# A change to a kernel

A Trainium2 kernel in Tile. Each change is traced through the code before it is run; then its result is given, and at the end why.

## The inputs

From the reference program:

~~~python
D_MODEL = 1024
BATCH = 1
SEQ = 1024
DEPTH = 1
MIX_WIDTH = D_MODEL
RWKV_WIDTH = MIX_WIDTH // 2
RWKV_HEAD = 64
RWKV_HEADS = RWKV_WIDTH // RWKV_HEAD
DECAY_LORA = 64
ICLR_LORA = 64
VMIX_LORA = 32
MLA_WIDTH = MIX_WIDTH - RWKV_WIDTH
MLA_V_HEAD = 64
MLA_HEADS = MLA_WIDTH // MLA_V_HEAD
MLA_NOPE = 64
MLA_ROPE = 32
Q_LORA = 384
KV_LORA = 256
ROPE_THETA = 10000.0
Q_BLOCK = 128
NORM_EPS = 1e-6
GN_EPS = 64e-5
SHIFT_WIDTH = 3 * RWKV_WIDTH + DECAY_LORA + ICLR_LORA
O_GR = SHIFT_WIDTH
O_CQ = O_GR + RWKV_WIDTH
O_CKV = O_CQ + Q_LORA
O_KR = O_CKV + KV_LORA
O_GM = O_KR + MLA_ROPE
IN_WIDTH = O_GM + MLA_WIDTH
kernel_name = 'hymba_rwkv7_mla_adaln_block'
_first_inputs = setup_inputs
~~~

The reference program's inputs, by name, type and shape:

~~~text
x: float32 [1, 1024, 1024]
c: float32 [1, 1024]
positions: int32 [1, 1024]
norm_g: float32 [1, 1024]
w_ada: float32 [1, 1024, 3072]
b_ada: float32 [1, 3072]
w_in: float32 [1, 1024, 3360]
w_vmix_down: float32 [0, 1024, 32]
mu_shift: float32 [1, 1664]
mu_vmix: float32 [0, 32]
w0: float32 [1, 512]
w_decay_up: float32 [1, 64, 512]
a0: float32 [1, 512]
w_iclr_up: float32 [1, 64, 512]
v0: float32 [0, 512]
w_vmix_up: float32 [0, 32, 512]
k_k: float32 [1, 512]
k_a: float32 [1, 512]
r_k: float32 [1, 8, 64]
lnx_w: float32 [1, 512]
lnx_b: float32 [1, 512]
q_norm_g: float32 [1, 384]
kv_norm_g: float32 [1, 256]
w_uq: float32 [1, 384, 768]
w_ukv: float32 [1, 256, 1024]
w_out: float32 [1, 1024, 1024]
final_g: float32 [1024]
~~~

## The kernel

This version passes the check below. Parts that the changes do not touch are left out, as marked.

~~~python
import math
from contextlib import ExitStack, contextmanager
import numpy as np
import concourse.bass as bass
import concourse.tile as tile
from concourse import mybir
from concourse._compat import with_exitstack
F32 = mybir.dt.float32
F32R = mybir.dt.float32r
BF16 = mybir.dt.bfloat16
I32 = mybir.dt.int32
AF = mybir.ActivationFunctionType
ALU = mybir.AluOpType
AX = mybir.AxisListType
PSUM = bass.MemoryType.PSUM
DRAM = bass.MemoryType.DRAM
P = 128
S = 1024
D = 1024
NK = D // P
HALF = 512
H = 8
NP = 4
RW = 512
C = 64
# ... lines 26 to 28 left out
O_CQ = 2176
O_CKV = 2560
O_KR = 2816
O_GM = 2848
EPS = 1e-6
# ... lines 34 to 51 stand in the diff
         ("inv", 1), ("sgn", 1), ("hs_a", 1), ("hs_b", 1), ("ones", 1), ("pw", 1)]
_COL = {}
for _n, _k in _COLS:
    _COL[_n] = sum(k for _, k in _COLS[: len(_COL)])
NCOL = sum(k for _, k in _COLS)
# ... lines 57 to 62 left out
def hymba_kernel(ctx: ExitStack, tc: tile.TileContext, x, pos, cols, cst, winit, w_ada, b_gate, w_in, w_lora, w0,
                 w_uqn, w_uqr, w_k, w_v, w_out, final_g, out, dbg=None):
    nc = tc.nc
    V, A, G, T, SY = nc.vector, nc.scalar, nc.gpsimd, nc.tensor, nc.sync
    def tap(name, ap):
        if dbg is not None and name in dbg:
            SY.dma_start(dbg[name], ap)
    def pool(stack, name, bufs=1, **kw):
        if kw.get("space") is not DRAM:
            kw["reuse_waits"] = "tile"
        return stack.enter_context(tc.tile_pool(name=name, bufs=bufs, **kw))
    const = pool(ctx, "const")
    dram = pool(ctx, "dram", space=DRAM)
# ... lines 76 to 79 left out
    def col(name, i=0):
        return colt[:, _COL[name] + i: _COL[name] + i + 1]
# ... lines 82 to 90 left out
    d_cos = dram.tile([P, S], F32, name="d_cos")
    d_sin = dram.tile([P, S], F32, name="d_sin")
    d_gate = dram.tile([1, D], F32, name="d_gate")
    d_bv = [dram.tile([P, S], F32, name=f"d_bv{p}") for p in range(NP)]
    d_y = [dram.tile([P, S], F32, name=f"d_y{p}") for p in range(NP)]
# ... lines 96 to 105 stand in the diff
    hTh = [hpool.tile([P, S], F32R, name=f"hTh{k}") for k in range(NK)]
    hTl = [hpool.tile([P, S], F32R, name=f"hTl{k}") for k in range(NK)]
    w_in_r = w_in.rearrange("(k p) n -> p k n", p=P)
    def load_w(c0, m, dst=wpool, nb=4):
        parts = []
        for q in range(2):
            ks = slice(q * 4, q * 4 + 4)
            raw = wpool.tile([P, 4, P], F32, tag="wraw", name="wraw", bufs=WRAW)
            hi = dst.tile([P, 4, P], F32R, tag="whi", name="whi", bufs=nb - 1)
            lo = dst.tile([P, 4, P], F32R, tag="wlo", name="wlo", bufs=nb - 1)
            SY.dma_start(raw[:, :, :m], w_in_r[:, ks, c0:c0 + m])
            A.copy(hi[:, :, :m], raw[:, :, :m])
            G.tensor_tensor(lo[:, :, :m], raw[:, :, :m], hi[:, :, :m].bitcast(F32), ALU.subtract)
            parts.append((hi, lo))
        return parts
    def mm3(ps, m, w, hsl, k, first, last):
        hi, lo = w[k // 4]
        a, b = hTh[k][:, hsl], hTl[k][:, hsl]
# ... lines 124 to 131 stand in the diff
    a0h = lwp.tile([P, 4], F32, name="a0h")
    V.tensor_scalar(a0h[:], colt[:, _COL["a0"]:_COL["a0"] + 4], 0.5, None, ALU.mult)
    kah = lwp.tile([P, 4], F32, name="kah")
    V.tensor_scalar(kah[:], colt[:, _COL["k_a"]:_COL["k_a"] + 4], 0.5, None, ALU.mult)
    kam = lwp.tile([P, 4], F32, name="kam")
# ... lines 137 to 145 stand in the diff
    def evac_shift(ti, dest):
        carry = []
        def f(h, ps):
            if dest is None:
                o = etile("pst")
            else:
                o = rkvp.tile([P, HALF], F32, tag="v" if dest[1] == "v" else "kr", name=f"rkv_{dest}_{h}",
# ... lines 153 to 175 left out
    csil = const.tile([P, 8], F32, name="csil")
    A.activation(csil[:], cc, AF.Tanh, scale=0.5)
    V.scalar_tensor_tensor(csil[:], csil[:], 1.0, cc, ALU.add, ALU.mult)
    V.tensor_scalar(csil[:], csil[:], 0.5, None, ALU.mult)
    w_ada_r = w_ada.rearrange("(e p) n -> p e n", p=P)
# ... lines 181 to 194 stand in the diff
        ws = [load_w(c0, P, *a) for (c0, _), a in zip(GROUP, ((), (), (st, 3)))]
        for i in range(8):
            junk = st.tile([P, D], F32, tag="junk", name="junk")
            ss = st.tile([P, 1], F32, tag="ss", name="ss", bufs=8)
            A.activation(junk[:], xt[i][:], AF.Square, accum_out=ss[:])
# ... lines 200 to 215 stand in the diff
            sc = st.tile([P, 2], F32, tag="sc", name="sc", bufs=2)
            V.tensor_scalar(sc[:, 0:1], mp[:, 0:1], col("b_shift", kt), None, ALU.add)
            V.tensor_scalar(sc[:, 1:2], mp[:, 1:2], bs1[:, kt:kt + 1], col("norm_g", kt), ALU.add, ALU.mult)
            for h in range(2):
                hs = slice(h * HALF, (h + 1) * HALF)
                tp = psA.tile([P, HALF], F32, tag="rp", name="tp")
# ... lines 222 to 229 left out
        for m in range(3):
            for h in range(2):
                GROUP[m][1](h, acc[m][h])
    for k in range(NK):
        tap(f"hT{k}", hTh[k][:].bitcast(F32))
    tap("LW", LW[:])
# ... lines 236 to 242 stand in the diff
                        evac(h, ps)
                    yield
        return lambda: load_w(c0, m), steps
    def shift_tile(p, nm):
        ti = {"r": 0, "k": 4, "v": 8}[nm] + p
        return proj(ti * P, P, evac_shift(ti, (p, nm)))
    def latent(which, c0, n, base):
        def ev(i):
            def f(h, ps):
                cr = etile("craw")
                A.copy(cr[:], ps[:])
# ... lines 254 to 260 stand in the diff
                if i == 0:
                    V.tensor_copy(r, sp[:])
                else:
                    V.tensor_tensor(r, r, sp[:], ALU.add)
                if i == n - 1:
                    V.tensor_scalar(r, r, 1.0 / (n * P), EPS, ALU.mult, ALU.add)
                    G.tensor_tensor(r, r, col("pw").to_broadcast([P, 4]), ALU.pow)
            return f
        return [proj(c0 + i * P, P, ev(i)) for i in range(n)]
    def tables():
        lim = 3.1415925
        for h in range(2):
# ... lines 273 to 280 left out
            V.tensor_scalar(nn[:], nn[:], 12582912.0, None, ALU.subtract)
            for part in (6.25, 0.033203125, 2 * math.pi - 6.25 - 0.033203125):
                V.scalar_tensor_tensor(ang[:], nn[:], -part, ang[:], ALU.mult, ALU.add)
            V.tensor_scalar(ang[:], ang[:], lim, -lim, ALU.min, ALU.max)
            V.scalar_tensor_tensor(nn[:], ang[:], -1.0, ang[:], ALU.mult, ALU.max)
            A.activation(nn[:], nn[:], AF.Sin, scale=-1.0, bias=hpi[:])
# ... lines 287 to 300 stand in the diff
            G.memset(t[a:a + 32, :, 0:32], 0.0)
    def t2(nm, shape=(P, 8, C)):
        return tm.tile(list(shape), F32, tag="t2", name=nm, bufs=5)
    def flat(t):
        return t[:].rearrange("p c t -> p (c t)")
    def prep(un):
        p, h = un["p"], un["h"]
        hs = slice(h * HALF, (h + 1) * HALF)
# ... lines 309 to 317 left out
        ps = psA.tile([P, 4, P], F32, tag="rp", name="zps")
# ... lines 319 to 325 left out
        ps = psA.tile([P, HALF], F32, tag="rp", name="nps")
# ... lines 327 to 333 left out
        ps = psA.tile([P, HALF], F32, tag="rp", name="aps")
# ... lines 335 to 342 left out
        ps = psA.tile([P, 8, C], F32, tag="rp", name="cps")
# ... lines 344 to 350 left out
        eL = ch.tile([P, 8], F32, tag="eL", name="eL", bufs=4)
        G.tensor_copy(eL[:], E[:, :, C])
        yield
        ps = psA.tile([P, HALF], F32, tag="rp", name="kps")
        for i in range(4):
            T.transpose(ps[:, i * P:(i + 1) * P], sq[:, i * P:(i + 1) * P], ident)
# ... lines 357 to 363 stand in the diff
            G.tensor_tensor(kb[rows, :, 1 - s, :], kw[rows], Ei[rows], ALU.mult)
        V.scalar_tensor_tensor(flat(kw), r[:], col("r_k", p), flat(kw), ALU.mult, ALU.mult)
        yield
        V.tensor_tensor(rq[:, :, 0, :], kn[:], E[:, :, 0:C], ALU.mult)
        V.scalar_tensor_tensor(kn[:], ta[:], 1.0, kn[:], ALU.add, ALU.mult)
# ... lines 369 to 371 left out
        ps = psA.tile([P, HALF], F32, tag="rp", name="bps")
        T.matmul(ps[:], lhsT=cs("blk"), rhs=flat(kw), start=True, stop=True)
        v = rkv.pop((p, "v", h))
        bv = t2("bv0", (P, HALF))
        V.tensor_tensor(bv[:], ps[:], v[:], ALU.mult)
        SY.dma_start(d_bv[p][:, hs], bv[:])
        un.update(eL=eL, rq=rq, kb=kb, v=v, GA=[[None, None], [None, None]])
        yield
    def products(un, q, s):
        p, h, kb, rq = un["p"], un["h"], un["kb"], un["rq"]
        ps = psA.tile([P, 4, P], F32, tag="rp", name="gps")
        rows = slice(s * 64, s * 64 + 64)
        for i in range(4):
            c = q * 4 + i
# ... lines 386 to 392 stand in the diff
        for b in range(2):
# ... lines 394 to 401 stand in the diff
        for c in range(8):
            T.transpose(ps[:, c, :], un["kb"][rows, c, :, :].rearrange("p a t -> p (a t)"), ident[rows, rows])
        A.activation(un["KB"][:, s], ps[:], AF.Copy, scale=col("hs_b" if s else "hs_a"))
    def turn_v(un, q):
        qs = slice(q * 4, q * 4 + 4)
        ps = psA.tile([64, 4, P], F32, tag="rt", name="vps")
        for i in range(4):
            c = q * 4 + i
            T.transpose(ps[:, i, :], un["v"][:, c * C:(c + 1) * C], ident)
        A.copy(un["ST"][64:128, qs, 0, :], ps[:, :, 0:64])
# ... lines 412 to 423 stand in the diff
            V.tensor_tensor(t, W[:, 0:n, u:u + 1].to_broadcast([P, n, m]),
                            N[:, u:u + 1, u + 1:32].to_broadcast([P, n, m]), ALU.mult)
            V.tensor_tensor(W[:, 0:n, u + 1:32], W[:, 0:n, u + 1:32], t, ALU.subtract)
        d = d_w[i][:].rearrange("n (i q) t -> q n i t", q=4)
        for q in range(4):
            SY.dma_start(d[q], W[q * 32:(q + 1) * 32])
    def fetch(un):
# ... lines 431 to 438 stand in the diff
            SY.dma_start(TT[a + 32:a + 64, :, 32:64], dw[s, 1])
            SY.dma_start(TT[a:a + 32, :, 0:32], dw[s, 0])
            V.transpose(flat(T1)[a:a + 32], flat(W1)[a:a + 32])
    def tmat(un):
        GA, TT, T1 = un["GA"], un["TT"], un["T1"]
        ps = psA.tile([P, 8, 32], F32, tag="rt", name="y1ps")
        for c in range(8):
            for s in range(2):
# ... lines 447 to 453 stand in the diff
        ps = psA.tile([P, 8, 32], F32, tag="rt", name="y2ps")
        for c in range(8):
            for s in range(2):
                a = s * 64
                T.matmul(ps[a:a + 32, c, :], lhsT=Y1[a + 32:a + 64, c, :], rhs=TT[a + 32:a + 64, c, 32:64],
# ... lines 459 to 469 left out
    def chain(un, nxt):
        p, h = un["p"], un["h"]
        ST, GA, TT, KB, rq, eL = (un[n] for n in ("ST", "GA", "TT", "KB", "rq", "eL"))
        lo, hi = slice(0, 64), slice(64, 128)
        rows = (lo, hi)
# ... lines 475 to 479 left out
        for c in range(8):
# ... lines 481 to 486 left out
            last = c == 7 and nxt is None
# ... lines 488 to 503 left out
            if not last:
                for s in range(2):
                    T.matmul(ps[rows[s], 2, :], lhsT=KB[:, s, c, :], rhs=UV[:, s, :], start=True, stop=True)
                dst, cn = (ST, c + 1) if c < 7 else (nxt["ST"], 0)
                with quick():
                    for s in range(2):
                        V.scalar_tensor_tensor(dst[rows[s], cn, s, :], ps[rows[s], 2, :], eL[rows[s], c:c + 1],
                                               Sd[rows[s]], ALU.mult, ALU.add)
            for s in range(2):
                T.matmul(Y[rows[s], c, :], lhsT=GA[s][c // 4][:, c % 4, C:2 * C], rhs=UV[:, s, :],
                         start=True, stop=False)
                T.matmul(Y[rows[s], c, :], lhsT=rq[rows[s], c, 1, :], rhs=ST[rows[s], c, s, :], start=False, stop=True)
            yield
# ... lines 517 to 532 stand in the diff
        G.tensor_tensor(ys[:], ys[:], s2[:, :, None].to_broadcast([P, 8, C]), ALU.mult)
# ... lines 534 to 540 stand in the diff
                rows = slice(s * 64, s * 64 + 64)
# ... lines 542 to 552 stand in the diff
        yield
    def gate_r(p):
        return proj(O_GR + p * P, P, evac_gate(d_gr[p]))
    def gate_m(p):
        return proj(O_GM + p * P, P, evac_gate(d_gm[p]))
    st2 = ExitStack()
    lat = {}
    def split_to(hi, lo, src, hi_eng="act", lo_eng="dve"):
        if hi_eng == "act":
            A.copy(hi, src)
        else:
            G.tensor_scalar(hi, src, 1.0, 1.0, ALU.mult, ALU.mult)
        (V if lo_eng == "dve" else G).tensor_tensor(lo, src, hi.bitcast(F32), ALU.subtract)
    def load_c(which, n, base, nm):
        chi = [cpool.tile([P, S], F32R, name=f"{nm}h{i}") for i in range(n)]
        clo = [cpool.tile([P, S], F32R, name=f"{nm}l{i}") for i in range(n)]
# ... lines 569 to 575 stand in the diff
                    V.tensor_scalar(dg[:, js], ident, rs[1][:, h * 4 + i:h * 4 + i + 1], None, ALU.mult)
                    T.matmul(ps[:, js], lhsT=col("ones").to_broadcast([P, P]), rhs=dg[:, js], start=True, stop=True)
            for i in range(n):
                t = etile("cr")
                SY.dma_start(t[:], d_c[base + i][:, hs])
                if which:
                    V.tensor_tensor(t[:], t[:], ps[:], ALU.mult)
                split_to(chi[i][:, hs], clo[i][:, hs], t[:])
        return chi, clo
    def load_up(w, g, n, c0, m, tag, raws, his, bufs=1):
        hi = his.tile([P, n, m], F32R, tag=tag + "h", name=tag + "h", bufs=bufs)
        lo = his.tile([P, n, m], F32R, tag=tag + "l", name=tag + "l", bufs=bufs)
        for k in range(n):
            raw = raws(tag + "r")[:, :m]
            SY.dma_start(raw, w[k * P:(k + 1) * P, c0:c0 + m])
            G.tensor_scalar(raw, raw, col(g, k), 1.0, ALU.mult, ALU.mult)
            split_to(hi[:, k], lo[:, k], raw)
        return hi, lo
    def up(ps, n, w, c0, m, ct, hs):
        hi, lo = w
        chi, clo = ct
        for k in range(n):
# ... lines 598 to 615 stand in the diff
                    T.matmul(ps[:], lhsT=ckv[0][k][:, ts_], rhs=wv[1][:, k, :], start=False, stop=False)
                    T.matmul(ps[:], lhsT=ckv[1][k][:, ts_], rhs=wv[0][:, k, :], start=False, stop=k == 1)
                    if k == 0:
                        yield
# ... lines 620 to 642 stand in the diff
        def put(j, f):
            at_.setdefault(j, []).append(f)
        if n < 8:
            g = prep(units[n])
            for j in PREP:
                put(j, lambda g=g: next(g, None))
# ... lines 649 to 651 left out
        if 1 <= n < 9:
            un = units[n - 1]
            put(0, lambda: alloc_b(un))
            put(1, lambda: fetch(un))
            for j, (f, a) in zip(TURN, ((turn_kb, 0), (turn_kb, 1), (turn_v, 0), (turn_v, 1))):
                put(j, lambda f=f, a=a: f(un, a))
            g2 = tmat(un)
            for j in TMAT:
                put(j, lambda g2=g2: next(g2, None))
        if 3 <= n < 11:
            g3 = post(units[n - 3])
# ... lines 663 to 668 stand in the diff
        at_ = after(n)
        rec = chain(units[n - 2], units[n - 1] if n % 2 == 0 else None) if 2 <= n < 10 else None
        for j in range(STEPS[n]):
            if rec is not None:
# ... lines 673 to 678 stand in the diff
                debt -= 1
# ... lines 680 to 792 stand in the diff
        for a in range(0, n, HALF):
            e = min(n, a + HALF)
            lastp = e == n
            T.matmul(sp[:, a:e], lhsT=qh[:, qs], rhs=kh[:, a:e], start=True, stop=False)
            T.matmul(sp[:, a:e], lhsT=qh[:, qs], rhs=kl[:, a:e], start=False, stop=False)
            T.matmul(sp[:, a:e], lhsT=ql[:, qs], rhs=kh[:, a:e], start=False, stop=not lastp)
            if lastp:
                T.matmul(sp[:, n - P:n], lhsT=identb[:], rhs=causb[:], start=False, stop=True)
# ... lines 801 to 807 stand in the diff
        G.tensor_scalar(pr[:, 0:n], pr[:, 0:n], sm[:], 1.0, ALU.mult, ALU.mult)
        return pr
    def turn(hp, s, i, pr):
        g, b = i // 2, i % 2
        if b == 0:
            PTs[hp, s, g] = [[at.tile([P, 4, 256], F32R, tag=f"PT{w}", name=f"PT{w}", bufs=3) for w in "hl"]
                             for _ in range(0, i + 2, 4)]
        bs = slice(b * P, (b + 1) * P)
        for j0 in range(0, i + 1, 4):
            m = min(4, i + 1 - j0)
            th, tl = PTs[hp, s, g][j0 // 4]
            tp = psB.tile([P, 4, P], F32, tag="tp", name="tp", bufs=2)
            for j in range(m):
                T.transpose(tp[:, j, :], pr[:, (j0 + j) * P:(j0 + j + 1) * P], ident)
            A.copy(th[:, 0:m, bs], tp[:, 0:m])
            V.tensor_tensor(tl[:, 0:m, bs], tp[:, 0:m], th[:, 0:m, bs].bitcast(F32), ALU.subtract)
    def mix(hp, s, g):
# ... lines 825 to 831 stand in the diff
            lw = Vt[:, j, hp, s, :, :].rearrange("p a d -> p (a d)")
            T.matmul(op[:, a:256], lhsT=lw, rhs=th[:, j % 4, a:256], start=j == 0, stop=False)
            T.matmul(op[:, a:256], lhsT=lw, rhs=tl[:, j % 4, a:256], start=False, stop=j == nj - 1)
# ... lines 835 to 841 stand in the diff
    def attend(hp):
        SY.dma_start(yg[hp][:], d_gm[hp][:])
        for s in range(2):
            for i in range(8):
                queue.append((hp, s, i, scores(hp, s, i)))
                if len(queue) > AHEAD:
                    drain()
    def drain():
        hp, s, i, pr = queue.pop(0)
        turn(hp, s, i, pr)
# ... lines 852 to 869 stand in the diff
    psC = pool(ctx, "psC", 8, space=PSUM)
    gb = o1.tile([P, D], F32, name="gb")
    SY.dma_start(gb[:], d_gate[:].to_broadcast([P, D]))
    fg = o1.tile([P, D], F32, name="fg")
    SY.dma_start(fg[:], final_g.to_broadcast([P, D]))
    yh = [o1.tile([P, S], F32R, name=f"yh{k}") for k in range(8)]
    yl = [o1.tile([P, S], F32R, name=f"yl{k}") for k in range(8)]
    wo = {}
    for n in range(2):
        for k in range(8):
# ... lines 880 to 888 left out
            raw = o1.tile([P, HALF], F32, tag="wor", name="wor", bufs=2)
            SY.dma_start(raw[:], w_out[k * P:(k + 1) * P, n * HALF:(n + 1) * HALF])
            G.tensor_tensor(raw[:], raw[:], gb[:, n * HALF:(n + 1) * HALF], ALU.mult)
            hi = o1.tile([P, HALF], F32R, tag="woh", name="woh", bufs=10)
            lo = o1.tile([P, HALF], F32R, tag="wol", name="wol", bufs=10)
            split_to(hi[:], lo[:], raw[:])
            wo[n, k] = (hi, lo)
    def omm(ps, n, k, i, first, last):
        ts_ = slice(i * P, (i + 1) * P)
        hi, lo = wo[n, k]
        T.matmul(ps, lhsT=yh[k][:, ts_], rhs=hi[:], start=first, stop=False)
        T.matmul(ps, lhsT=yh[k][:, ts_], rhs=lo[:], start=False, stop=False)
        T.matmul(ps, lhsT=yl[k][:, ts_], rhs=hi[:], start=False, stop=last)
# ... lines 902 to 912 left out
        ps = psC.tile([P, HALF], F32, tag="po", name="po")
# ... lines 914 to 924 left out
def _layout(inputs):
# ... lines 926 to 931 left out
        return np.repeat(v.reshape(H, 1, 64), 2, axis=1).reshape(-1)
    ada = f["b_ada"][0]
    parts = {
# ... lines 935 to 940 left out
    parts["inv"] = np.tile(inv.astype(np.float32), 8)
    parts["sgn"] = np.tile(np.repeat(np.array([-1.0, 1.0], np.float32), 16), 4)
# ... lines 943 to 984 left out
~~~

## The check

Each version is built for the chip and then run in the instruction-level simulator with its race detector on. The run must end, and the outputs must be finite and agree with the reference within bounds. A version can fail by a data race, a semaphore race, a deadlock, NaN or inf, wrong values, a read of memory that it has not written, or a refusal by the build. The simulator fills memory that was never written with NaN and refuses most reads of bytes that still belong to an earlier tile. Tile gives a tile its slot at its first write; tiles of one tag take their slots in the order in which the code first writes them, while other ready work may be reordered; a deadlock over slots is found when the kernel is built.

## Change 1, to the kernel above

~~~diff
--- before.py
+++ after.py
@@ -34,18 +34,18 @@
 GN_EPS = 64e-5
 KAPPA = math.exp(-0.5)
 PRIO = 3000
-QUICK = 300
+QUICK = 30
 BKR = 6
 BV = 4
-NGA = 10
-AHEAD = 2
+CB = {"GA": 10, "rq": 3, "KB": 2, "ST": 2, "N": 1}
+AHEAD = 3
 WRAW = 2
 PREP = (0, 1, 2, 3, 4, 5, 7)
 PROD = (8, 9, 13, 14)
 TURN = (2, 3, 4, 5)
 TMAT = (11, 13)
 STEPS = (16, 16, 24, 24, 24, 24, 24, 24, 24, 24, 9)
-RATE = (2.3, 2.3, 1.6, 1.6, 1.6, 1.6, 1.6, 1.6, 1.8, 2.0, 1.0)
+RATE = (2.3, 2.3, 2, 2, 2, 2, 2, 2, 1.7, 0.7, 1)
 SCALE = 96 ** -0.5
 _COLS = [("c", 8), ("norm_g", 8), ("b_shift", 8), ("b_scale", 8), ("mu", 13), ("a0", 4), ("k_k", 4),
          ("k_a", 4), ("r_k", 4), ("lnx_w", 8), ("lnx_b", 8), ("q_g", 3), ("kv_g", 2),
@@ -96,10 +96,12 @@
     d_gr = [dram.tile([P, S], F32, name=f"d_gr{p}") for p in range(NP)]
     d_gm = [dram.tile([P, S], F32, name=f"d_gm{p}") for p in range(NP)]
     d_c = [dram.tile([P, S], F32, name=f"d_c{p}") for p in range(5)]
-    d_kr = dram.tile([32, S], F32, name="d_kr")
+    d_kr = dram.tile([2, 32, S], F32, name="d_kr")
     d_n = [dram.tile([32, 32, 32], F32, name=f"d_n{i}") for i in range(8)]
     d_w = [dram.tile([32, 32, 32], F32, name=f"d_w{i}") for i in range(8)]
-    d_qr = [[dram.tile([P, S], F32R, name=f"d_qr{i}{j}") for j in range(2)] for i in range(2)]
+    d_qr = dram.tile([2, H, 32, S], F32, name="d_qr")
+    held = ExitStack()
+    ch = pool(held, "ch", side="right")
     right = ExitStack()
     hpool = pool(right, "hT", side="right")
     wpool = pool(right, "wst", side="right")
@@ -124,8 +126,13 @@
         T.matmul(ps[:m], lhsT=hi[:, k % 4, :m], rhs=a, start=first, stop=False)
         T.matmul(ps[:m], lhsT=hi[:, k % 4, :m], rhs=b, start=False, stop=False)
         T.matmul(ps[:m], lhsT=lo[:, k % 4, :m], rhs=a, start=False, stop=last)
-    rp = ctx.enter_context(ExitStack())
-    lwp = pool(rp, "lwp")
+    evp = pool(ctx, "evp")
+    banks = ExitStack()
+    psM = pool(banks, "psM", 2, space=PSUM)
+    banks_a = ExitStack()
+    psA = pool(banks_a, "psA", 2, space=PSUM)
+    left = ExitStack()
+    lwp = pool(left, "lwp")
     LW = lwp.tile([P, S], F32, name="LW")
     hpi = lwp.tile([P, 1], F32, name="hpi")
     V.memset(hpi[:], math.pi / 2)
@@ -137,9 +144,7 @@
     V.tensor_scalar(kam[:], kah[:], -1.0, 1.0, ALU.mult, ALU.add)
     omu = lwp.tile([P, 13], F32, name="omu")
     V.tensor_scalar(omu[:], colt[:, _COL["mu"]:_COL["mu"] + 13], -1.0, 1.0, ALU.mult, ALU.add)
-    psA = pool(rp, "psA", 2, space=PSUM)
-    evp = pool(rp, "evp")
-    rkvp = pool(rp, "rkvp")
+    rkvp = pool(left, "rkvp")
     rkv = {}
     def etile(nm):
         return evp.tile([P, HALF], F32, tag="e2", name=nm, bufs=3)
@@ -181,14 +186,18 @@
     GROUP = [(O_LORA, evac_shift(12, None)), (RW, evac_shift(4, (0, "k"))), (0, evac_shift(0, (0, "r")))]
     with ExitStack() as s0:
         st = pool(s0, "st0")
-        xt = [st.tile([P, D], F32, name=f"xt{i}") for i in range(8)]
+        xt = [ch.tile([P, D], F32, tag=t, name=f"xt{i}", bufs=CB[t])
+              for i, t in enumerate(("rq", "rq", "rq", "KB", "KB", "ST", "ST", "N"))]
         bs1 = st.tile([P, 8], F32, name="bs1")
         V.tensor_scalar(bs1[:], colt[:, _COL["b_scale"]:_COL["b_scale"] + 8], 1.0, None, ALU.add)
         def load_ada(kt):
-            t = st.tile([P, 8, 2, P], F32, tag="wa", name="wa", bufs=2)
-            SY.dma_start(t[:, :, 0, :], w_ada_r[:, :, kt * P:(kt + 1) * P])
-            SY.dma_start(t[:, :, 1, :], w_ada_r[:, :, D + kt * P:D + (kt + 1) * P])
-            return t
+            parts = []
+            for q in range(4):
+                t = ch.tile([P, 2, 2, P], F32, tag="GA", name="wa", bufs=CB["GA"])
+                for g in range(2):
+                    SY.dma_start(t[:, :, g, :], w_ada_r[:, 2 * q:2 * q + 2, g * D + kt * P:g * D + (kt + 1) * P])
+                parts += [t[:, 0], t[:, 1]]
+            return parts
         for i in range(8):
             SY.dma_start(xt[i][:], x[i * P:(i + 1) * P, :])
         wa = [load_ada(0)]
@@ -200,16 +209,16 @@
             V.tensor_scalar(ss[:], ss[:], 1.0 / D, EPS, ALU.mult, ALU.add)
             G.tensor_tensor(ss[:], ss[:], col("pw"), ALU.pow)
             V.tensor_scalar(xt[i][:], xt[i][:], ss[:], None, ALU.mult)
-        acc = [[psA.tile([P, HALF], F32, tag=t, name=f"acc{m}{h}", bufs=1 if m == 1 else 2)
+        acc = [[(psM if m == 0 else psA).tile([P, HALF], F32, tag=t, name=f"acc{m}{h}", bufs=1 if m == 1 else 2)
                 for h, t in enumerate(tags)] for m, tags in enumerate((("mm", "mm"), ("rc", "ry"), ("rt", "rt")))]
         for kt in range(NK):
             w = wa[kt]
             if kt + 1 < NK:
                 wa.append(load_ada(kt + 1))
             ma = st.tile([P, 2, P], F32, tag="ma", name="ma", bufs=2)
-            V.tensor_scalar(ma[:], w[:, 0], csil[:, 0:1], None, ALU.mult)
+            V.tensor_scalar(ma[:], w[0], csil[:, 0:1], None, ALU.mult)
             for e in range(1, 8):
-                V.scalar_tensor_tensor(ma[:], w[:, e], csil[:, e:e + 1], ma[:], ALU.mult, ALU.add)
+                V.scalar_tensor_tensor(ma[:], w[e], csil[:, e:e + 1], ma[:], ALU.mult, ALU.add)
             mp = psA.tile([P, 2], F32, tag="rp", name="mp")
             T.matmul(mp[:, 0:1], lhsT=ma[:, 0, :], rhs=col("ones"), start=True, stop=True)
             T.matmul(mp[:, 1:2], lhsT=ma[:, 1, :], rhs=col("ones"), start=True, stop=True)
@@ -236,7 +245,7 @@
     def proj(c0, m, evac):
         def steps(w):
             for h in range(2):
-                ps = psA.tile([P, HALF], F32, tag="mm", name="mm")
+                ps = psM.tile([P, HALF], F32, tag="mm", name="mm")
                 for k in range(NK):
                     mm3(ps, m, w, slice(h * HALF, (h + 1) * HALF), k, k == 0, k == NK - 1)
                     if k == NK - 1:
@@ -254,7 +263,7 @@
                 SY.dma_start(d_c[base + i][:, h * HALF:(h + 1) * HALF], cr[:])
                 sq = etile("csq")
                 A.activation(sq[:], ps[:], AF.Square)
-                sp = psA.tile([P, 4], F32, tag="mm", name="lps")
+                sp = psM.tile([P, 4], F32, tag="mm", name="lps")
                 for j in range(4):
                     T.matmul(sp[:, j:j + 1], lhsT=sq[:, j * P:(j + 1) * P], rhs=col("ones"), start=True, stop=True)
                 r = rs[which][:, h * 4:h * 4 + 4]
@@ -287,14 +296,34 @@
             A.activation(ang[:], ang[:], AF.Sin, scale=col("sgn"))
             SY.dma_start(d_cos[:, hs], nn[:])
             SY.dma_start(d_sin[:, hs], ang[:])
+    def rotate(x, n, hs, dst, tile=None, tabs=None):
+        swap = [(i + 16) % 32 for i in range(32)]
+        tile = tile or (lambda nm, dt=F32: evp.tile([P, HALF], dt, tag="e2", name=nm, bufs=3))
+        x = x[0:n]
+        y = tile("rot")[0:n]
+        V.stream_shuffle(y, x, swap)
+        for i, (t, d) in enumerate(((x, d_cos), (y, d_sin))):
+            if tabs is None:
+                tab = tile("tab")[0:n]
+                SY.dma_start(tab, d[0:n, hs])
+            else:
+                tab = tabs[i][:, hs]
+            V.tensor_tensor(t, t, tab, ALU.mult)
+        V.tensor_tensor(x, x, y, ALU.add)
+        hi = tile("rh", F32R)[0:n]
+        lo = tile("rl", F32R)[0:n]
+        A.copy(hi, x)
+        V.tensor_tensor(lo, x, hi.bitcast(F32), ALU.subtract)
+        SY.dma_start(dst[0], hi.bitcast(F32))
+        SY.dma_start(dst[1], lo.bitcast(F32))
     def krope():
         def ev(h, ps):
+            hs = slice(h * HALF, (h + 1) * HALF)
             kr = etile("kraw")
             A.copy(kr[0:32], ps[0:32])
-            SY.dma_start(d_kr[:, h * HALF:(h + 1) * HALF], kr[0:32])
+            rotate(kr, 32, hs, [d_kr[j, :, hs] for j in range(2)])
         return proj(O_KR, 32, ev)
-    tm = pool(rp, "tm")
-    ch = pool(rp, "ch")
+    tm = pool(left, "tm")
     TTs = [ch.tile([P, 8, C], F32, name=f"TT{i}") for i in range(2)]
     for t in TTs:
         for a in (32, 96):
@@ -357,7 +386,7 @@
         kn = t2("kn")
         V.scalar_tensor_tensor(flat(kn), k[:], col("k_k", p), ps[:], ALU.mult, ALU.mult)
         kb = tm.tile([P, 8, 2, C], F32, tag="kb", name="kb", bufs=2)
-        rq = ch.tile([P, 8, 2, C], F32, tag="rq", name="rq", bufs=3)
+        rq = ch.tile([P, 8, 2, C], F32, tag="rq", name="rq", bufs=CB["rq"])
         G.tensor_tensor(rq[:, :, 1, :], r[:].rearrange("p (c t) -> p c t", t=C), E[:, :, 1:], ALU.mult)
         for s in range(2):
             rows = slice(s * 64, s * 64 + 64)
@@ -386,7 +415,7 @@
             T.matmul(ps[:, i, :], lhsT=kb[rows, c, :, :].rearrange("p a t -> p (a t)"),
                      rhs=rq[rows, c, :, :].rearrange("p a t -> p (a t)"), start=True, stop=True)
         mk = cs("m_b" if s else "m_a")
-        ga = ch.tile([P, 4, P], F32, tag="GA", name="GA", bufs=NGA)
+        ga = ch.tile([P, 4, P], F32, tag="GA", name="GA", bufs=CB["GA"])
         un["GA"][s][q] = ga
         V.tensor_tensor(ga[:], ps[:], mk[:, None, :].to_broadcast([P, 4, P]), ALU.mult)
         dn = d_n[2 * p + h][:].rearrange("(s q c b) i j -> s q b i c j", s=2, q=2, b=2)
@@ -394,8 +423,8 @@
             rr = slice(s * 64 + b * 32, s * 64 + b * 32 + 32)
             SY.dma_start(dn[s, q, b], ga[rr, :, b * 32:b * 32 + 32])
     def alloc_b(un):
-        un["KB"] = ch.tile([P, 2, 8, C], F32, tag="KB", name="KB", bufs=2)
-        un["ST"] = ch.tile([P, 8, 2, C], F32, tag="ST", name="ST", bufs=2)
+        un["KB"] = ch.tile([P, 2, 8, C], F32, tag="KB", name="KB", bufs=CB["KB"])
+        un["ST"] = ch.tile([P, 8, 2, C], F32, tag="ST", name="ST", bufs=CB["ST"])
     def turn_kb(un, s):
         ps = psA.tile([P, 8, C], F32, tag="rt", name="tps")
         rows = slice(s * 64, s * 64 + 64)
@@ -412,12 +441,12 @@
         A.copy(un["ST"][0:64, qs, 1, :], ps[:, :, 64:128])
     def invert(un):
         i = 2 * un["p"] + un["h"]
-        N = tm.tile([P, 32, 32], F32, tag="N", name="N")
+        N = ch.tile([P, 32, 32], F32, tag="N", name="N", bufs=CB["N"])
         for q in range(4):
             SY.dma_start(N[q * 32:(q + 1) * 32], d_n[i][:])
-        W = tm.tile([P, 8, 32], F32, tag="W", name="W")
+        W = ch.tile([P, 8, 32], F32, tag="W", name="W")
         SY.dma_start(W[:].rearrange("p i t -> p (i t)"), winit)
-        tp = tm.tile([P, 128], F32, tag="wtmp", name="wtmp")
+        tp = ch.tile([P, 128], F32, tag="wtmp", name="wtmp")
         for u in range(31):
             n, m = u // 4 + 1, 31 - u
             t = tp[:, :n * m].rearrange("p (i t) -> p i t", i=n)
@@ -431,8 +460,8 @@
         i = 2 * un["p"] + un["h"]
         TT = un["TT"] = TTs[un["h"]]
         dw = d_w[i][:].rearrange("(s c b) i j -> s b i c j", s=2, b=2)
-        W1 = tm.tile([P, 8, 32], F32, tag="W1", name="W1")
-        T1 = un["T1"] = tm.tile([P, 8, 32], F32, tag="T1", name="T1")
+        W1 = ch.tile([P, 8, 32], F32, tag="W1", name="W1")
+        T1 = un["T1"] = ch.tile([P, 8, 32], F32, tag="T1", name="T1")
         for s in range(2):
             a = s * 64
             SY.dma_start(W1[a:a + 32], dw[s, 0])
@@ -447,7 +476,7 @@
                 a = s * 64
                 T.matmul(ps[a + 32:a + 64, c, :], lhsT=GA[s][c // 4][a:a + 32, c % 4, 32:64], rhs=T1[a:a + 32, c, :],
                          start=True, stop=True)
-        Y1 = tm.tile([P, 8, 32], F32, tag="Y1", name="Y1")
+        Y1 = ch.tile([P, 8, 32], F32, tag="Y1", name="Y1")
         A.mul(Y1[32:64], ps[32:64], -1.0)
         V.tensor_scalar(Y1[96:128], ps[96:128], -1.0, None, ALU.mult)
         yield
@@ -517,16 +546,16 @@
     def post(un):
         p, h, Y = un["p"], un["h"], un["Y"]
         hs = slice(h * HALF, (h + 1) * HALF)
-        ys = tm.tile([P, 8, C], F32, tag="p2", name="ys", bufs=2)
+        ys = evp.tile([P, 8, C], F32, tag="p2", name="ys", bufs=2)
         A.copy(ys[:], Y[:])
-        s1 = tm.tile([P, 8], F32, tag="s1", name="s1")
+        s1 = evp.tile([P, 8], F32, tag="s1", name="s1")
         V.tensor_reduce(s1[:], ys[:], AX.X, ALU.add)
         V.tensor_scalar(s1[:], s1[:], 1.0 / C, None, ALU.mult)
         G.tensor_tensor(ys[:], ys[:], s1[:, :, None].to_broadcast([P, 8, C]), ALU.subtract)
         yield
-        y2 = tm.tile([P, 8, C], F32, tag="p2", name="y2", bufs=2)
+        y2 = evp.tile([P, 8, C], F32, tag="p2", name="y2", bufs=2)
         A.activation(y2[:], ys[:], AF.Square)
-        s2 = tm.tile([P, 8], F32, tag="s2", name="s2")
+        s2 = evp.tile([P, 8], F32, tag="s2", name="s2")
         V.tensor_reduce(s2[:], y2[:], AX.X, ALU.add)
         V.tensor_scalar(s2[:], s2[:], 1.0 / C, GN_EPS, ALU.mult, ALU.add)
         G.tensor_tensor(s2[:], s2[:], col("pw").to_broadcast([P, 8]), ALU.pow)
@@ -534,7 +563,8 @@
         for _ in range(3):
             yield
         for q in range(2):
-            ps = psA.tile([64, 4, P], F32, tag="rt", name="ytps")
+            last = p == NP - 1 and h == 1
+            ps = (psM if last else psA).tile([64, 4, P], F32, tag="mm" if last else "rt", name="ytps")
             for i in range(4):
                 T.transpose(ps[:, i, :], ys[:, q * 4 + i, :], ident)
             for s in range(2):
@@ -542,11 +572,11 @@
                 A.activation(y2[rows, q * 4:q * 4 + 4, :], ps[:, :, rows], AF.Identity,
                              scale=col("lnx_w", 2 * p + s)[0:64], bias=col("lnx_b", 2 * p + s)[0:64])
             yield
-        bv = tm.tile([P, HALF], F32, tag="p2", name="bv", bufs=2)
+        bv = evp.tile([P, HALF], F32, tag="p2", name="bv", bufs=2)
         SY.dma_start(bv[:], d_bv[p][:, hs])
         y2f = y2[:].rearrange("p c t -> p (c t)")
         G.tensor_tensor(y2f, bv[:], y2f, ALU.add)
-        gr = tm.tile([P, HALF], F32, tag="p2", name="gr", bufs=2)
+        gr = evp.tile([P, HALF], F32, tag="p2", name="gr", bufs=2)
         SY.dma_start(gr[:], d_gr[p][:, hs])
         V.tensor_tensor(gr[:], y2f, gr[:], ALU.mult)
         SY.dma_start(d_y[p][:, hs], gr[:])
@@ -569,7 +599,7 @@
         for h in range(2):
             hs = slice(h * HALF, (h + 1) * HALF)
             if which:
-                ps = psA.tile([P, HALF], F32, tag="mm", name="rps")
+                ps = psM.tile([P, HALF], F32, tag="mm", name="rps")
                 dg = etile("dg")
                 for i in range(4):
                     js = slice(i * P, (i + 1) * P)
@@ -598,18 +628,69 @@
             T.matmul(ps, lhsT=hi[:, k, c0:c0 + m], rhs=chi[k][:, hs], start=k == 0, stop=False)
             T.matmul(ps, lhsT=hi[:, k, c0:c0 + m], rhs=clo[k][:, hs], start=False, stop=False)
             T.matmul(ps, lhsT=lo[:, k, c0:c0 + m], rhs=chi[k][:, hs], start=False, stop=k == n - 1)
+            if k < n - 1:
+                yield
+    def load_qk(hp, raws=etile):
+        return (load_up(w_k, "kv_g", 2, hp * P, P, "wk", raws, b1), load_up(w_uqn, "q_g", 3, hp * P, P, "wq", raws, b1))
+    def heads_qk(hp, w):
+        wk, wq = w
+        for n, w, ct, dst in ((2, wk, lat["ckv"], KT), (3, wq, lat["cq"], QT)):
+            for h in range(2):
+                hs = slice(h * HALF, (h + 1) * HALF)
+                ps = psM.tile([P, HALF], F32, tag="mm", name="qkps")
+                yield from up(ps[:], n, w, 0, P, ct, hs)
+                for s in range(2):
+                    rows = slice(s * 64, s * 64 + 64)
+                    t = dst[hp % 2]
+                    A.copy(t[0:64, s, 0, hs], ps[rows])
+                    V.tensor_tensor(t[0:64, s, 1, hs], ps[rows], t[0:64, s, 0, hs].bitcast(F32), ALU.subtract)
+                yield
+        for s in range(2):
+            G.dma_start(QT[hp % 2][64:96, s], d_qr[:, 2 * hp + s].rearrange("j r t -> r j t"))
+    KT, QT = [], []
+    def qk_tiles(pool, b):
+        KT.append(pool.tile([96, 2, 2, S], F32R, name=f"kt{b}"))
+        QT.append(pool.tile([96, 2, 2, S], F32R, name=f"qt{b}"))
+        for s in range(2):
+            G.dma_start(KT[b][64:96, s], d_kr[:].rearrange("j r t -> r j t"))
+    def latents():
+        nonlocal cpool, b1
+        left.close()
+        cpool = pool(st2, "cT")
+        b1 = pool(st2, "b1")
+        lat["cq"] = load_c(0, 3, 0, "cq")
+        yield
+        lat["ckv"] = load_c(1, 2, 3, "ckv")
+        yield
+        lat["wr"] = [load_up(w_uqr, "q_g", 3, 0, P, "wq", etile, b1)]
+        yield
     def values():
-        nonlocal cpool, Vt
+        nonlocal Vt
         right.close()
-        cpool = pool(st2, "cT", side="right")
-        Vt = pool(st2, "vt", side="right").tile([P, 8, NP, 2, 2, C], F32R, name="Vt")
+        Vt = pool(st2, "vt").tile([P, 8, NP, 2, 2, C], F32R, name="Vt")
+        ckv = lat["ckv"]
         with ExitStack() as s2:
-            b2 = pool(s2, "b2v", side="right")
-            lat["ckv"] = ckv = load_c(1, 2, 3, "ckv")
-            lat["cq"] = load_c(0, 3, 0, "cq")
-            wv = load_up(w_v, "kv_g", 2, 0, 512, "wv", etile, b2)
+            b2 = pool(s2, "b2v")
+            def raws(nm):
+                return b2.tile([P, HALF], F32, tag="raw", name=nm, bufs=4)
+            def qrope(i, h):
+                hs = slice(h * HALF, (h + 1) * HALF)
+                ps = psM.tile([P, HALF], F32, tag="mm", name="qrps")
+                yield from up(ps[:], 3, lat["wr"][i], 0, P, lat["cq"], hs)
+                q1 = b2.tile([P, HALF], F32, tag="q1", name="q1", bufs=2)
+                A.copy(q1[:], ps[:])
+                rotate(q1, P, hs, [d_qr[j, 4 * i:4 * i + 4, :, hs].rearrange("h r t -> (h r) t") for j in range(2)],
+                       lambda nm, dt=F32: b2.tile([P, HALF], dt, tag=nm, name=nm, bufs=2), tabs)
+                yield
+            tabs = []
+            lat["wr"].append(load_up(w_uqr, "q_g", 3, P, P, "wr", raws, b2))
+            wv = load_up(w_v, "kv_g", 2, 0, 512, "wv", raws, b2)
+            for d in (d_cos, d_sin):
+                tabs.append(b2.tile([P, S], F32, name="tabs", tag="tabs", bufs=2))
+                SY.dma_start(tabs[-1][:], d[:])
+            yield from qrope(0, 0)
             for i in range(8):
-                ps = psA.tile([P, HALF], F32, tag="mm", name="vps")
+                ps = psM.tile([P, HALF], F32, tag="mm", name="vps")
                 ts_ = slice(i * P, (i + 1) * P)
                 for k in range(2):
                     T.matmul(ps[:], lhsT=ckv[0][k][:, ts_], rhs=wv[0][:, k, :], start=k == 0, stop=False)
@@ -620,23 +701,62 @@
                 pv = ps[:].rearrange("p (a b d) -> p a b d", b=2, d=C)
                 for s in range(2):
                     A.copy(Vt[:, i, :, s, s, :], pv[:, :, s, :])
+                for s in range(2):
                     V.tensor_tensor(Vt[:, i, :, s, 1 - s, :], pv[:, :, s, :], Vt[:, i, :, s, s, :].bitcast(F32),
                                     ALU.subtract)
                 yield
-    cpool = Vt = None
+                if i in (0, 2, 4):
+                    yield from qrope((i + 2) // 4, (i + 2) // 2 % 2)
+            w = load_qk(0, raws)
+        qk_tiles(pool(st2, "qk0"), 0)
+        yield from heads_qk(0, w)
+    cpool = Vt = b1 = None
     units = [dict(p=i // 2, h=i % 2) for i in range(8)]
+    def gate_row():
+        for q in range(4):
+            qs = slice(q * 256, (q + 1) * 256)
+            ag = wpool.tile([P, 256], F32, tag="ag", name="ag")
+            for e in range(8):
+                wg = wpool.tile([P, 256], F32, tag="wg", name="wg", bufs=2)
+                SY.dma_start(wg[:], w_ada_r[:, e, 2 * D + q * 256:2 * D + (q + 1) * 256])
+                if e % 2:
+                    yield
+                if e == 0:
+                    V.tensor_scalar(ag[:], wg[:], csil[:, 0:1], None, ALU.mult)
+                else:
+                    V.scalar_tensor_tensor(ag[:], wg[:], csil[:, e:e + 1], ag[:], ALU.mult, ALU.add)
+            gs = wpool.tile([1, 256], F32, tag="gs", name="gs")
+            SY.dma_start(gs[:], b_gate[:, qs])
+            gp = psM.tile([1, 256], F32, tag="mm", name="gp")
+            T.matmul(gp[:], lhsT=col("ones"), rhs=ag[:], start=True, stop=True)
+            V.tensor_tensor(gs[:], gp[:], gs[:], ALU.add)
+            V.tensor_scalar(gs[:], gs[:], 0.5, None, ALU.mult)
+            SY.dma_start(d_gate[:, qs], gs[:])
+        yield
     tiles = [shift_tile(0, "v"), shift_tile(1, "k"), shift_tile(1, "r"), shift_tile(1, "v")]
     tiles += latent(1, O_CKV, 2, 3) + [gate_r(0)] + [shift_tile(2, n) for n in "krv"]
-    tiles += [gate_r(1), gate_r(2)] + [shift_tile(3, n) for n in "krv"]
-    tiles += latent(0, O_CQ, 3, 0) + [gate_r(3), krope()] + [gate_m(i) for i in range(4)]
+    tiles += [gate_r(1), krope(), gate_r(2)] + [shift_tile(3, n) for n in "krv"]
+    tiles += latent(0, O_CQ, 3, 0) + [gate_r(3)] + [gate_m(i) for i in range(4)]
     def filler():
         ws = [tiles[0][0]()]
+        gr = gate_row()
         for i, (_, steps) in enumerate(tiles):
             if i + 1 < len(tiles):
                 ws.append(tiles[i + 1][0]())
-            if i == 12:
+            if i == 9:
                 tables()
-            yield from steps(ws[i])
+            if i >= 4:
+                next(gr, None)
+            if i == len(tiles) - 1:
+                while not turned:
+                    yield
+                la = latents()
+                for j, _ in enumerate(steps(ws[i])):
+                    if j % 3 == 0:
+                        next(la, None)
+                    yield
+            else:
+                yield from steps(ws[i])
         yield from values()
     def after(n):
         at_ = {}
@@ -663,6 +783,7 @@
             for j in range(8):
                 put(j, lambda g3=g3: next(g3, None))
         return at_
+    turned = []
     fill = filler()
     debt = 0.0
     for n in range(11):
@@ -673,6 +794,8 @@
                 next(rec, None)
             for f in at_.pop(j, ()):
                 f()
+            if n == 8 and j == TURN[3]:
+                turned.append(1)
             debt += RATE[n]
             while debt >= 1:
                 next(fill, None)
@@ -680,113 +803,29 @@
         assert not at_, at_.keys()
     for _ in fill:
         pass
-    rp.close()
+    held.close()
+    banks_a.close()
     for p in range(NP):
         tap(f"y{p}", d_y[p][:])
         tap(f"gm{p}", d_gm[p][:])
     for p in range(5):
         tap(f"c{p}", d_c[p][:])
-    tap("kr", d_kr[:])
     tap("cos", d_cos[:])
     tap("sin", d_sin[:])
-    yp_pool = pool(ctx, "yp")
+    yp_pool = pool(ctx, "yp", side="right")
     yg = [yp_pool.tile([P, S], F32, name=f"yg{p}") for p in range(NP)]
-    left = ExitStack()
-    b1 = pool(left, "b1")
-    psB = pool(left, "psB", space=PSUM)
-    qk = pool(left, "qk")
-    NB = 4
-    KT = [[qk.tile([96, S], F32R, name=f"kt{b}{j}") for j in range(2)] for b in range(NB)]
-    QT = [[qk.tile([96, S], F32R, name=f"qt{b}{j}") for j in range(2)] for b in range(NB)]
-    with ExitStack() as s2:
-        b2 = pool(s2, "b2")
-        def b2raw(nm):
-            return b2.tile([P, 256], F32, tag="raw", name=nm, bufs=2)
-        cos = b2.tile([P, S], F32, name="cos")
-        sin = b2.tile([P, S], F32, name="sin")
-        SY.dma_start(cos[:], d_cos[:])
-        SY.dma_start(sin[:], d_sin[:])
-        swap = [(i + 16) % 32 for i in range(32)]
-        kp = slice(64, 96)
-        for h in range(2):
-            hs = slice(h * HALF, (h + 1) * HALF)
-            kr = b2.tile([P, HALF], F32, tag="q1", name="kr", bufs=2)
-            SY.dma_start(kr[kp], d_kr[:, hs])
-            ks = b2.tile([P, HALF], F32, tag="q2", name="ks", bufs=2)
-            V.stream_shuffle(ks[kp], kr[kp], swap)
-            V.tensor_tensor(kr[kp], kr[kp], cos[kp, hs], ALU.mult)
-            G.tensor_tensor(ks[kp], ks[kp], sin[kp, hs], ALU.mult)
-            G.tensor_tensor(kr[kp], kr[kp], ks[kp], ALU.add)
-            split_to(KT[0][0][kp, hs], KT[0][1][kp, hs], kr[kp])
-        for b in range(1, NB):
-            for j in range(2):
-                G.dma_start(KT[b][j][kp], KT[0][j][kp])
-        wr = load_up(w_uqr, "q_g", 3, 0, 256, "wr", b2raw, b2)
-        for i in range(2):
-            for h in range(2):
-                hs = slice(h * HALF, (h + 1) * HALF)
-                ps = psB.tile([P, HALF], F32, tag="mm", name="qrps")
-                up(ps[:], 3, wr, i * P, P, lat["cq"], hs)
-                q1 = b2.tile([P, HALF], F32, tag="q1", name="q1", bufs=2)
-                A.copy(q1[:], ps[:])
-                q2 = b2.tile([P, HALF], F32, tag="q2", name="q2", bufs=2)
-                V.stream_shuffle(q2[:], q1[:], swap)
-                V.tensor_tensor(q1[:], q1[:], cos[:, hs], ALU.mult)
-                G.tensor_tensor(q2[:], q2[:], sin[:, hs], ALU.mult)
-                G.tensor_tensor(q1[:], q1[:], q2[:], ALU.add)
-                qh = b2.tile([P, HALF], F32R, tag="qh", name="qh", bufs=2)
-                ql = b2.tile([P, HALF], F32R, tag="ql", name="ql", bufs=2)
-                split_to(qh[:], ql[:], q1[:])
-                G.dma_start(d_qr[i][0][:, hs], qh[:])
-                G.dma_start(d_qr[i][1][:, hs], ql[:])
-    at = pool(left, "at", 2)
+    st3 = ExitStack()
+    qk_tiles(pool(st3, "qk1", side="right"), 1)
+    at = pool(st3, "at", 2, side="right")
+    psB = pool(banks, "psB", space=PSUM)
     rss = b1.tile([P, 8], F32, name="rss")
     V.tensor_scalar(rss[:], rs[0][:], SCALE, None, ALU.mult)
     rsn = b1.tile([P, 8], F32, name="rsn")
     V.tensor_scalar(rsn[:], rs[0][:], -SCALE, None, ALU.mult)
-    def b1raw(nm):
-        return b1.tile([P, P], F32, tag="raw", name=nm, bufs=4)
-    def gate_row():
-        for h in range(2):
-            cl = slice(2 * D + h * HALF, 2 * D + (h + 1) * HALF)
-            ag = at.tile([P, HALF], F32, tag="ag", name="ag", bufs=1)
-            for e in range(8):
-                wg = at.tile([P, HALF], F32, tag="wg", name="wg")
-                SY.dma_start(wg[:], w_ada_r[:, e, cl])
-                if e == 0:
-                    V.tensor_scalar(ag[:], wg[:], csil[:, 0:1], None, ALU.mult)
-                else:
-                    V.scalar_tensor_tensor(ag[:], wg[:], csil[:, e:e + 1], ag[:], ALU.mult, ALU.add)
-            gs = at.tile([P, HALF], F32, tag="wg", name="gs")[0:1]
-            SY.dma_start(gs, b_gate[:, h * HALF:(h + 1) * HALF])
-            gp = psB.tile([1, HALF], F32, tag="mm", name="gp")
-            T.matmul(gp[:], lhsT=col("ones"), rhs=ag[:], start=True, stop=True)
-            V.tensor_tensor(gs, gp[:], gs, ALU.add)
-            V.tensor_scalar(gs, gs, 0.5, None, ALU.mult)
-            SY.dma_start(d_gate[:, h * HALF:(h + 1) * HALF], gs)
-    def heads_qk(hp):
-        wk = load_up(w_k, "kv_g", 2, hp * P, P, "wk", b1raw, b1)
-        wq = load_up(w_uqn, "q_g", 3, hp * P, P, "wq", b1raw, b1)
-        for n, w, ct, dst in ((2, wk, lat["ckv"], KT), (3, wq, lat["cq"], QT)):
-            for h in range(2):
-                hs = slice(h * HALF, (h + 1) * HALF)
-                ps = psB.tile([P, HALF], F32, tag="mm", name="qkps")
-                up(ps[:], n, w, 0, P, ct, hs)
-                for s in range(2):
-                    rows = slice(s * 64, s * 64 + 64)
-                    t = dst[(2 * hp + s) % NB]
-                    A.copy(t[0][0:64, hs], ps[rows])
-                    V.tensor_tensor(t[1][0:64, hs], ps[rows], t[0][0:64, hs].bitcast(F32), ALU.subtract)
-        for s in range(2):
-            hd = 2 * hp + s
-            r = slice((hd % 4) * 32, (hd % 4) * 32 + 32)
-            for j in range(2):
-                G.dma_start(QT[hd % NB][j][64:96], d_qr[hd // 4][j][r])
     PTs = {}
     def scores(hp, s, i):
-        hd = 2 * hp + s
-        qh, ql = QT[hd % NB]
-        kh, kl = KT[hd % NB]
+        qh, ql = (QT[hp % 2][:, s, j] for j in range(2))
+        kh, kl = (KT[hp % 2][:, s, j] for j in range(2))
         n = (i + 1) * P
         qs = slice(i * P, (i + 1) * P)
         sp = psB.tile([P, S], F32, tag="s", name="sp", bufs=2)
@@ -801,7 +840,7 @@
         mx = at.tile([P, 1], F32, tag="mx", name="mx", bufs=4)
         V.reduce_max(mx[:], sp[:, 0:n], axis=AX.X)
         V.tensor_scalar(mx[:], mx[:], rsn[:, i:i + 1], None, ALU.mult)
-        pr = at.tile([P, S], F32, tag="pr", name="pr", bufs=3)
+        pr = at.tile([P, S], F32, tag="pr", name="pr", bufs=4)
         sm = at.tile([P, 1], F32, tag="sm", name="sm", bufs=4)
         A.activation(pr[:, 0:n], sp[:, 0:n], AF.Exp, scale=rss[:, i:i + 1], bias=mx[:], accum_out=sm[:])
         V.reciprocal(sm[:], sm[:])
@@ -825,7 +864,7 @@
         nj = 2 * g + 2
         yp = yg[hp]
         PT = PTs.pop((hp, s, g))
-        op = psB.tile([P, 256], F32, tag="op", name="op")
+        op = psM.tile([P, 256], F32, tag="mm", name="op")
         for j in range(nj):
             a = P if j == nj - 1 else 0
             th, tl = PT[j // 4]
@@ -835,7 +874,7 @@
         gs = slice(g * 256, (g + 1) * 256)
         main = slice(s * 64, s * 64 + 64)
         rest = slice(64 - s * 64, 128 - s * 64)
-        oc = at.tile([P, 256], F32, tag="oc", name="oc")
+        oc = evp.tile([P, 256], F32, tag="p2", name="oc", bufs=2)
         A.copy(oc[main], op[rest])
         V.tensor_tensor(oc[main], op[main], oc[main], ALU.add)
         G.tensor_tensor(yp[main, gs], oc[main], yp[main, gs], ALU.mult)
@@ -852,18 +891,18 @@
         if i % 2:
             mix(hp, s, i // 2)
     queue = []
-    heads_qk(0)
     for hp in range(NP):
         if hp + 1 < NP:
-            heads_qk(hp + 1)
+            for _ in heads_qk(hp + 1, load_qk(hp + 1)):
+                pass
         with tc.high_priority(offset=PRIO):
             attend(hp)
     with tc.high_priority(offset=PRIO):
         while queue:
             drain()
-    gate_row()
+    st3.close()
     st2.close()
-    left.close()
+    banks.close()
     for p in range(NP):
         tap(f"yg{p}", yg[p][:])
     o1 = pool(ctx, "o1")
~~~

### Trace

1. The diff, hunk by hunk.
- Constants: `QUICK` 30, a `CB` table, `AHEAD` 3, new `RATE`.
- DRAM: `d_kr` becomes [2,32,S], `d_qr` becomes [2,H,32,S] F32. `ch` moves to the right side under `held`, below `hT` and `wst`.
- `evp` goes to `ctx`; `psM` (2 banks) and `psA` are separate; `lwp`, `rkvp`, `tm` go under `left`.
- Start phase: `xt` in `ch` tags rq/KB/ST/N, `wa` in tag GA, `acc` m=0 in `psM`.
- `proj`, `lps`, `rps`: `psM` tag mm.
- `rotate` is new, and `krope` calls it. N, W, wtmp, W1, T1, Y1 move from `tm` to `ch`.
- `post`: tiles in `evp`; the last unit's `ytps` in `psM`.
- `up` becomes a generator; `load_qk`, `heads_qk`, `qk_tiles`, `latents` and `values` are rebuilt; `gate_row` moves into the filler.
- Tile order, `filler` and `turned` are new.
- Tail: `yp`, `qk1`, `at` on the right, `psB` under `banks`, `pr` bufs 4, `op` in `psM`, `oc` in `evp`.

2. Start-phase slots. Does `xt` fit the shared tags? `xt` is 1024 x 4 = 4 KiB; rq, KB and ST are 8*2*64*4 = 4 KiB, and N is 32*32*4 = 4 KiB. The counts 3, 2, 2, 1 give eight tiles. `wa` is 2*2*128*4 = 2 KiB, the size of GA; one `load_ada` takes 4 of 10 slots, and two kt are live (8). At kt+2 the first two new tiles take the spare slots and the rest wait for kt's reads, which come earlier in the code. Closed.

3. PSUM. `psM` has 2 banks. The printed `psA` tags are rp 2, rc 1, ry 1, rt 2 = 6; total 8. After `banks_a.close()`, `psB` holds s (2 slots x 4 KiB = 4 banks) and tp (2): 2+4+2 = 8. Closed. `banks` holds psM then psB, so the close order is last in, first out.

4. Filler schedule. `proj` yields once per k, 16 per tile. Calls made by the start of n=2: 2*16*2.3 = 73. `v1` (index 3) ends at 64. By n=4: 73.6+96 = 169; `v2` (index 9) ends at 160. By n=6: 265; `v3` is now index 15 and ends at 256. Each key exists before its pop.
For kr with six slots: `k3h0` is written near 216, during the last step of n=4; live then are the second halves of k2 and r2, so 2+4 = 6. v has four slots: `v3h0` near 248 follows `turn_v` of unit 4, at n=5 j=4,5. No slot cycle.

5. `rotate` under `krope`. Are the cosines written first? `tables()` runs at i == 9 and krope is index 11, so yes. Rows 0:32 replace rows 64:96; `inv` is tiled 8 times over 16 and `sgn` 4 times over 32, so the rows are equal. e2 has 3 slots: kr, rot, tab; the second tab takes the slot of the finished first; then kr, rh, rl. At most three are live. The stores bitcast to F32 on the SP queue, so no cast. The loads into F32R tiles use `G.dma_start`, where the Trainium skill (DMA: Bandwidth & Descriptors) allows the cast. Closed.

6. `gate_row`. Yields: 4 per q x 4 = 16, plus the final one: 17 calls finish it. `if i >= 4: next(gr, None)` gives i=4..23 = 20 calls, all before `right.close()`. `gp` has no yield inside. `d_gate` is complete before `gb` reads it.

7. `turned` and `left.close()`. It is set at n=8, j=5, after the last `turn_v`. Tile 23 starts at call 368; n=8 starts at 361.6, so the filler waits at most briefly. `kb` and `v` have had their last reads written. The tiles of `chain` stand in left-out lines, so their pool cannot be checked. `latents` has 4 yields and j = 0,3,..15 gives 6 calls. `rps` beside the open gate bank uses 2 of 2 mm slots, and its second half needs only reads already written. Closed.

8. `values`. `qrope` order: (0,0), then i=0 gives (0,1), i=2 gives (1,0), i=4 gives (1,1). `lat["wr"][0]` sits in b1 tag wq with one slot; `load_qk(0, raws)` rewrites it only after all four. `d_qr` is fully written before `heads_qk(0)` reads it. The last `post` in `psM` holds one mm bank beside one filler bank. Closed.

9. Pool nesting. Left: const, evp, (left closed), cT, b1, vt, b2v closed, qk0. Right: ch closed, yp, qk1, at. Each side closes in order.

10. Does the attention phase fit? These pools are open together, in bytes per partition.
- - evp: e2 3*2048 + p2 2*2048 = 10240, plus s1 and s2 at 32 each and cy 4*32 = 10432.
- cT: (3+2) pairs of 4096 = 40960.
- b1: wk 2*1024, wq 2*1536 = 5120, plus rss and rsn 64 = 5184.
- vt: 8*4*2*2*64*4 = 32768.
- qk0: two tiles of 2*2*1024*4 = 32768.
Left without const: 122112.
- yp: 4*4096 = 16384. qk1: 32768.
- at: pr 4*4096 = 16384; PTh and PTl 6*4096 = 24576; mx and sm 8 words or more, 256 with 32-byte slots. Sum 41216.
Right: 90368. Total 212480.
The Trainium skill (SBUF) gives 224 - 16 = about 208 KiB, about 212,800 bytes, so about 320 bytes remain for `const`.

11. What must `const` hold? The printed `_COLS` entries alone have 82+6 = 88 columns, 352 bytes; `csil` takes 32. `turn` still reads `ident` (128 fp32, 512 bytes): 896 bytes, already above that. `cs("blk")`, `m_a` and `m_b` are used as 128-wide operands beside it, and `identb` and `causb` are live in `scores`. The allocation lines are left out, but the only SBUF pool opened before these is `const`, so about 2.9 KiB is likely.

12. Cross-check against the passing version: yp 16384, b1 7232, qk 65536, at 12288+24576+2048+4096+2048+256 = 45312, cT and vt 73728: 208192. With about 3 KiB of const that is about 211200, under about 212,800, so the count agrees with a pass. The change removes ag, wg, oc (8192) and raw (2048), and adds the still-open evp (10432) and a fourth pr (4096): net +4288. The sum becomes about 215500, some 2.4 KB over.

13. Can any term be absent? `evp` is in `ctx` and serves `oc` and the `load_up` raws; cT feeds `heads_qk(hp + 1)`; Vt feeds `mix`; st2 closes only after the queue is drained. All are live together. The skill words the limit as approximate, which leaves some doubt.

14. Other phases: `values` is 10432+40960+5184+32768 plus b2v 44032 = 133376, beside ch of roughly 63 KiB; it fits. The recurrence phase gains 4 KiB in `wst`, and its hidden tags prevent a total.

15. Weighing: schedule, slots, banks and data order close. The one finding is the SBUF total while `at` is open, met at build on any schedule. The forecast is a refusal for space, with doubt left by the hidden const lines and the approximate limit.

Verdict before the run: the build refuses it (chance of passing: 36 in 100).

### Result

The version was refused by the build.

~~~text
ValueError: Not enough space for pool "at" with 40.25 kb per partition, max_allocated=0 in MemoryType.SB. There was 36.65625 kb per partition left
  Pool allocated at kernel.py:73
  line 1021, in kernel: hymba_kernel(tc, *args, out)
~~~

## Trying a fix

Steps 10 to 15 found this fault. The message's 40.25 kb is the 41216 bytes of `at`; 36.65625 kb left is 37536, so 3680 are missing. A repair must free them while keeping `AHEAD` 3. The 4096 bytes of `p2` need not outlive `post`: `ch` can hold them.

~~~diff
--- before.py
+++ after.py
@@ -547,5 +547,5 @@
         p, h, Y = un["p"], un["h"], un["Y"]
         hs = slice(h * HALF, (h + 1) * HALF)
-        ys = evp.tile([P, 8, C], F32, tag="p2", name="ys", bufs=2)
+        ys = ch.tile([P, 8, C], F32, tag="p2", name="ys", bufs=2)
         A.copy(ys[:], Y[:])
         s1 = evp.tile([P, 8], F32, tag="s1", name="s1")
@@ -554,5 +554,5 @@
         G.tensor_tensor(ys[:], ys[:], s1[:, :, None].to_broadcast([P, 8, C]), ALU.subtract)
         yield
-        y2 = evp.tile([P, 8, C], F32, tag="p2", name="y2", bufs=2)
+        y2 = ch.tile([P, 8, C], F32, tag="p2", name="y2", bufs=2)
         A.activation(y2[:], ys[:], AF.Square)
         s2 = evp.tile([P, 8], F32, tag="s2", name="s2")
@@ -573,9 +573,9 @@
                              scale=col("lnx_w", 2 * p + s)[0:64], bias=col("lnx_b", 2 * p + s)[0:64])
             yield
-        bv = evp.tile([P, HALF], F32, tag="p2", name="bv", bufs=2)
+        bv = ch.tile([P, HALF], F32, tag="p2", name="bv", bufs=2)
         SY.dma_start(bv[:], d_bv[p][:, hs])
         y2f = y2[:].rearrange("p c t -> p (c t)")
         G.tensor_tensor(y2f, bv[:], y2f, ALU.add)
-        gr = evp.tile([P, HALF], F32, tag="p2", name="gr", bufs=2)
+        gr = ch.tile([P, HALF], F32, tag="p2", name="gr", bufs=2)
         SY.dma_start(gr[:], d_gr[p][:, hs])
         V.tensor_tensor(gr[:], y2f, gr[:], ALU.mult)
@@ -875,5 +875,5 @@
         main = slice(s * 64, s * 64 + 64)
         rest = slice(64 - s * 64, 128 - s * 64)
-        oc = evp.tile([P, 256], F32, tag="p2", name="oc", bufs=2)
+        oc = evp.tile([P, 256], F32, tag="e2", name="oc", bufs=3)
         A.copy(oc[main], op[rest])
         V.tensor_tensor(oc[main], op[main], oc[main], ALU.add)
~~~

`held` closes after the last `post`, so `evp` is 4096 bytes smaller beside `at`: 41632 remain for 41216, 416 spare. While `ch` is open its growth equals the cut in `evp`. `oc` now shares three `e2` slots with the raws of `load_qk`; each is short-lived and waits only for earlier code, so no slot cycle appears. The refusal may have hidden a scheduling deadlock or wrong values elsewhere, which is the main remaining risk. Chance of passing: 75 in 100.

The patched version passed the check.

The run confirms that the bytes now fit and that `oc` can share `e2` without a slot deadlock; the patched version was not run on a chip. The patch cures the fault for the check and keeps `AHEAD` 3 and four `pr` slots. It gives up the separate slots of `oc`, which now queues with the raws of `load_qk`. `s1` and `s2`, also used only by `post`, could move to `ch`, for 64 bytes more.

## Why change 1 failed

The pools open together must fit one partition. That rule comes from the message; the 208 KiB total is the Trainium skill's approximate figure (SBUF). Before the change, `evp` stood under `rp`, which `rp.close()` ended ahead of the attention phase, and `pr` had three slots.

On a chip. The build refuses this version, so no program exists and nothing reaches a chip.

The trace in hindsight. The forecast was right. Steps 10 to 12 decided it: the sum of `at` is exact, and the net growth of 4288 recounts.

Step 12 is false in "some 2.4 KB over": the message gives 3680 bytes. Its `const` of "about 3 KiB" rested on left-out lines. With the trace's other sums and about 212,800 bytes, the message implies about 4000, likely, since no line prints it.

Step 7 is false in "`latents` has 4 yields": it has 3, which the 6 calls still cover.

The result settles the 32-byte slots of `mx` and `sm`. The message prints no total, so it does not confirm the approximate limit of step 13. The slot, bank and ordering steps were not tested by the refused version. The patched version passed the check with `pr`, `AHEAD` and the PSUM pools as the change set them; only the homes of `p2` and `oc` differ.

To carry over. When a change keeps a pool open into a later phase or raises a `bufs` count there, add up in bytes every pool open together at that phase on both sides. Set the net growth against the slack of the passing version, which may be under 1 KiB.
